# A change to a kernel

A Trainium2 kernel in raw Bass. Each change is traced through the code before it is run; then its result is given, and at the end why.

## The inputs

From the reference program:

~~~python
D_MODEL = 2048
BATCH = 1
SEQ = 256
DEPTH = 1
D_MIX = D_MODEL
D_CONV = D_MIX // 2
D_ATT = D_MIX - D_CONV
HEAD_DIM = 64
N_HEADS = D_ATT // HEAD_DIM
CONV_WIDTH = 31
IDX_HEADS = 16
IDX_DIM = 64
TOPK_MAX = 256
Q_BLOCK = 128
REL_BUCKETS = 32
REL_MAX_DIST = 128
PEER_HEADS = 8
PEER_KEYS = 128
PEER_N = PEER_KEYS * PEER_KEYS
PEER_DKEY = 256
PEER_TOPK = 16
PEER_BLOCK = 128
LN_EPS = 1e-5
ALPHA = (2.0 * DEPTH) ** 0.25
BETA = (8.0 * DEPTH) ** -0.25
COL_GLU = 2 * D_CONV
COL_Q = D_ATT
COL_K = D_ATT
COL_V = D_ATT
COL_QIDX = IDX_HEADS * IDX_DIM
COL_KIDX = IDX_DIM
COL_WIDX = IDX_HEADS
D_IN = COL_GLU + COL_Q + COL_K + COL_V + COL_QIDX + COL_KIDX + COL_WIDX
SPLITS = (COL_GLU,
          COL_GLU + COL_Q,
          COL_GLU + COL_Q + COL_K,
          COL_GLU + COL_Q + COL_K + COL_V,
          COL_GLU + COL_Q + COL_K + COL_V + COL_QIDX,
          COL_GLU + COL_Q + COL_K + COL_V + COL_QIDX + COL_KIDX)
_drawn_inputs = setup_inputs
def setup_inputs(seed: int = 0) -> dict:
    key = jax.random.key(seed)
    ks = jax.random.split(key, 24)
    f32 = jnp.float32
    sd = D_MODEL ** -0.5
    def nrm(k, shape, s):
        return jax.random.normal(k, shape, f32) * s
    x = jax.random.normal(ks[0], (BATCH, SEQ, D_MODEL), f32)
    w_in = jnp.concatenate([
        nrm(ks[1], (DEPTH, D_MODEL, COL_GLU), sd),
        nrm(ks[2], (DEPTH, D_MODEL, COL_Q), sd),
        nrm(ks[3], (DEPTH, D_MODEL, COL_K), sd),
        nrm(ks[4], (DEPTH, D_MODEL, COL_V), sd * BETA),
        nrm(ks[5], (DEPTH, D_MODEL, COL_QIDX), sd),
        nrm(ks[6], (DEPTH, D_MODEL, COL_KIDX), sd),
        nrm(ks[7], (DEPTH, D_MODEL, COL_WIDX), sd),
    ], axis=-1)
    w_out = nrm(ks[8], (DEPTH, D_MIX, D_MODEL), BETA * D_MIX ** -0.5)
    b_out = nrm(ks[9], (DEPTH, D_MODEL), 0.01)
    dw_w = nrm(ks[10], (DEPTH, CONV_WIDTH, D_CONV), CONV_WIDTH ** -0.5)
    dw_b = nrm(ks[11], (DEPTH, D_CONV), 0.01)
    conv_ln_g = 1.0 + nrm(ks[12], (DEPTH, D_CONV), 0.01)
    conv_ln_b = nrm(ks[13], (DEPTH, D_CONV), 0.01)
    rel_bias = nrm(ks[14], (REL_BUCKETS, N_HEADS), 0.5)
    ln1_g = 1.0 + nrm(ks[15], (DEPTH, D_MODEL), 0.01)
    ln1_b = nrm(ks[16], (DEPTH, D_MODEL), 0.01)
    peer_wq = nrm(ks[17], (DEPTH, D_MODEL, PEER_HEADS * PEER_DKEY), sd)
    peer_sub_keys = nrm(ks[18], (DEPTH, PEER_HEADS, 2, PEER_KEYS, PEER_DKEY // 2), (PEER_DKEY // 2) ** -0.5)
    peer_u = nrm(ks[19], (DEPTH, PEER_N, D_MODEL), sd)
    peer_v = nrm(ks[20], (DEPTH, PEER_N, D_MODEL), BETA)
    ln2_g = 1.0 + nrm(ks[21], (DEPTH, D_MODEL), 0.01)
    ln2_b = nrm(ks[22], (DEPTH, D_MODEL), 0.01)
    return {"x": x, "w_in": w_in, "w_out": w_out, "b_out": b_out,
            "dw_w": dw_w, "dw_b": dw_b, "conv_ln_g": conv_ln_g, "conv_ln_b": conv_ln_b,
            "rel_bias": rel_bias, "ln1_g": ln1_g, "ln1_b": ln1_b,
            "peer_wq": peer_wq, "peer_sub_keys": peer_sub_keys,
            "peer_u": peer_u, "peer_v": peer_v, "ln2_g": ln2_g, "ln2_b": ln2_b}
def setup_inputs(seed=0):
    import zlib
    import numpy as np
    out = dict(_drawn_inputs(seed))
    spreads = {}
    factors = {'dw_b': 3.054, 'conv_ln_g': 4.06, 'conv_ln_b': 4.456, 'ln2_g': 5.523, 'ln2_b': 5.651}
    for name, (base, spread) in spreads.items():
        noise = np.random.default_rng([zlib.crc32(name.encode()), seed]).standard_normal(out[name].shape)
        drawn = base * np.exp(spread * noise) if base else spread * noise
        out[name] = __import__('jax').numpy.asarray(drawn.astype(out[name].dtype))
    for name, factor in factors.items():
        out[name] = (out[name] * factor).astype(out[name].dtype)
    return out
~~~

## The kernel

This version passes the check below. Parts that the changes do not touch are left out, as marked.

~~~python
from contextlib import ExitStack
import concourse.bass as bass
import numpy as np
from concourse import mybir
# ... lines 5 to 10 stand in the diff
P = 128
D = 2048
S = 256
TI = S // P
KC = D // P
DC = D // 2
CC = DC // P
TAPS = 31
HD = 64
NH = 16
# ... lines 21 to 23 left out
PH = 8
PK = 128
TOP = 16
SLOTS = PH * TOP
EPS = 1e-5
ALPHA = 2.0 ** 0.25
NEG = -1.0e30
FILL = -1.0e37
TAKEN = -3.0e38
UNIT = 2048
RING = 4
U_IDX, U_GLU, U_V, U_QK, U_OUT, U_WQ, U_END = 0, 8, 24, 32, 48, 64, 80
KWCOL = P + NH
SKEW = S + P - 1
G = 4
RG = 2
GROUPS = SLOTS // G
def layer(nc, xT, x_tok, w_stream, w_kw, w_sub, conv_p, cln, bucket1h, rel_bias,
          b_out, ln1_col, ln_rows, u_tab, v_tab, out):
    with ExitStack() as ctx:
        def sb(name, shape, dt=F32):
            return ctx.enter_context(nc.sbuf_tensor(name, shape, dt))
        def sem(name):
            return ctx.enter_context(nc.semaphore(name))
        psum = ctx.enter_context(nc.psum_tensor("psum", [P, 8, 512], F32))
# ... lines 49 to 86 stand in the diff
        mean_w = sb("mean_w", [P, P])
        ones_row = sb("ones_row", [1, P])
        iota_i = sb("iota_i", [P, TI * TOP * TOP], I32)
        iota_f = sb("iota_f", [P, TI * TOP * TOP])
        onehot = sb("onehot", [BUCKETS, SKEW])
        relb = sb("relb", [BUCKETS, NH])
        dist_row = sb("dist_row", [NH, SKEW])
        conv_sb = sb("conv_sb", [P, CC * (TAPS + 1)])
        conv_c = sb("conv_c", [P, TAPS + 1])
        cln_sb = sb("cln_sb", [P, 2 * CC])
        ln1c = sb("ln1c", [P, 2 * KC])
        eps = sb("eps", [P, 1])
        kidxT = sb("kidxT", [P, S])
        widx = sb("widx", [P, TI * NH])
        qidx = [tmp("attention", S) for k in range(2)]
        rel = [tmp("attention", 2 * (S + P)).rearrange("p (j s) -> p j s", j=2) for k in range(2)]
        acc = [tmp("attention", P), tmp("attention", S)]
        acc_b = [tmp("attention", P), tmp("attention", S)]
        best8 = [sb("best8_0", [P, 8]), sb("best8_1", [P, 8])]
        mask = [tmp("attention", P), tmp("attention", S)]
# ... lines 107 to 123 left out
        sw = [tmp("peer", TI * PK).rearrange("p (i k) -> p i k", i=TI) for k in range(2)]
        sw2 = tmp("peer", TI * PK).rearrange("p (i k) -> p i k", i=TI)
# ... lines 126 to 136 left out
        gsum = sb("gsum", [P, TI * PH])
        ginv = sb("ginv", [P, TI * PH])
        eid = sb("eid", [P, TI, SLOTS], I32)
        eslot = [sb(f"eslot{k}", [P, G], I32) for k in range(RG)]
        dots = [sb(f"dots{k}", [P, G]) for k in range(RG)]
# ... lines 142 to 149 stand in the diff
        pool_const = sem("pool_const")
        causal = sem("causal")
        dve_step = sem("dve_step")
        w_used = sem("w_used")
        kw_done, kw_copied = sem("kw_done"), sem("kw_copied")
        qidx_copied, score_done, relu_done, idx_added = (sem(n) for n in ("qidx_copied", "score_done", "relu_done", "idx_added"))
        row_done, row_copied, flip_done, bias_copied = (sem(n) for n in ("row_done", "row_copied", "flip_done", "bias_copied"))
        iota_done = sem("iota_done")
        scored, masked = sem("scored"), sem("masked")
        sig_done, glu_done, conv_done = sem("sig_done"), sem("glu_done"), sem("conv_done")
        v_copied = sem("v_copied")
        mean_done, centred, squared, var_done, sd_done, normed, conv_out = (
            sem(n) for n in ("mean_done", "centred", "squared", "var_done", "sd_done", "normed", "conv_out"))
        qk_copied, logit_done, logit_read, max_done, exp_done = (
# ... lines 164 to 169 stand in the diff
        gate_sub, gate_exp, picked = sem("gate_sub"), sem("gate_exp"), sem("picked")
        eslot_done = sem("eslot_done")
        u_in = [sem(f"u_in{k}") for k in range(RG * G)]
        v_in = [sem(f"v_in{k}") for k in range(RG * G)]
        dots_done, gelu_done, diag_done, y_done = (sem(n) for n in ("dots_done", "gelu_done", "diag_done", "y_done"))
        var2, sd2, res_done = sem("var2"), sem("sd2"), sem("res_done")
        passed = {e: sem(f"passed_{e}") for e in ("pe", "act", "dve", "pool")}
        block = ctx.enter_context(nc.Block())
# ... lines 178 to 191 stand in the diff
            sp.wait_ge(out_done, 16 * TI)
        @block.gpsimd
        def _(pool):
            pool.memset(ident[:, :], 0.0)
            pool.memset(ident_a[:, :], 0.0)
            pool.memset(flip[:, :], 0.0)
            pool.memset(mean_w[:, :], 1.0 / DC)
            pool.memset(ones_row[:, :], 1.0)
            pool.memset(eps[:, :], EPS)
            pool.iota(iota_i[:, :].rearrange("p (r j) -> p r j", j=TOP), [[0, TI * TOP], [1, TOP]], channel_multiplier=0).then_inc(pool_const, 1)
            pool.wait_ge(pool_const, 1)
            pool.affine_select(out=ident[:, :], in_=ident[:, :], compare_op=ALU.not_equal, fill=1.0,
                               base=0, pattern=[[-1, P]], channel_multiplier=1)
            pool.affine_select(out=ident_a[:, :], in_=ident_a[:, :], compare_op=ALU.not_equal, fill=ALPHA,
# ... lines 206 to 226 stand in the diff
            pool.wait_ge(picked, 1)
            for i in range(TI):
                with pool.Fori(0, GROUPS // RG) as r:
                    for k in range(RG):
                        g = r * RG + (k + i * GROUPS)
                        pool.wait_ge(dots_done, g + 1)
                        pool.wait_ge(y_done, g + 1)
                        pool.sem_inc(passed["pool"], 1)
                        pool.tensor_copy(eslot[k][:, :], eid[:, i, bass.ds((r * RG + k) * G, G)]).then_inc(eslot_done, 1)
                        pool.wait_ge(eslot_done, g + 1)
                        pool.sem_inc(passed["pool"], 1)
                        for tab, dst, land in ((u_tab, u_ring, u_in), (v_tab, v_ring, v_in)):
                            for j in range(G):
                                pool.indirect_dma_start(
                                    dst[k * G + j], None, tab,
                                    bass.IndirectOffsetOnAxis(ap=eslot[k][:, j:j + 1], axis=0),
# ... lines 243 to 268 stand in the diff
                for i in range(TI):
                    for j in range(2):
                        n = (i + 1) * P
                        last = pe.matmul(ps[2 + 2 * j + k % 2][:, span(i)],
                                         qidx[k % 2][j * HD:(j + 1) * HD, i * P:(i + 1) * P],
                                         kidxT[j * HD:(j + 1) * HD, 0:n], start=True, stop=True)
                last.then_inc(score_done, 1)
            with pe.Fori(0, CC // RING) as r:
# ... lines 277 to 283 stand in the diff
            pe.wait_ge(skew_in, 16)
# ... lines 285 to 291 stand in the diff
                for k in range(2):
# ... lines 293 to 308 stand in the diff
            for c in range(CC):
                last = pe.matmul(ps[7][:, 0:S], mean_w[:, :], convT[:, c, :], start=c == 0, stop=c == CC - 1)
# ... lines 311 to 318 stand in the diff
                for i in range(TI):
                    n = (i + 1) * P
                    for j in range(2):
# ... lines 322 to 332 left out
            def values(hp):
                pe.wait_ge(pt_copied, hp * 2 + 2)
                pe.wait_ge(att_done, hp + 1)
                for i in range(TI):
                    for j in range(2):
                        for b in range(i + 1):
                            last = pe.matmul(ps[6][:, (2 * i + j) * HD:(2 * i + j + 1) * HD],
                                             pT[i][:, (j * (i + 1) + b) * P:(j * (i + 1) + b + 1) * P],
                                             v_sb[:, b, bass.ds(hp * P + j * HD, HD)], start=b == 0, stop=b == i)
                last.then_inc(pv_done, 1)
            pe.wait_ge(glu_done, CC + 2)
            qk(0, 0)
# ... lines 345 to 351 stand in the diff
                    hp = r * 2 + (k + 1)
                    qk(hp, 1 - k)
                    turn(hp - 1)
# ... lines 355 to 362 left out
            pe.wait_ge(att_done, CC + 1)
            for m in range(4):
                for c in range(2):
                    for i in range(TI):
# ... lines 367 to 393 stand in the diff
                                            x1[:, i, (2 * m + c) * P:(2 * m + c + 1) * P], ident[:, :])
                last.then_inc(xn_turned, 1)
            def key_scores(u, k):
                pe.wait_ge(qc_copied, u + 3)
                pe.wait_ge(key_copied, u + 1)
                for i in range(TI):
# ... lines 400 to 413 stand in the diff
            for i in range(TI):
                pe.wait_ge(x1_done, i + 1)
                if i == 0:
                    pe.wait_ge(key_copied, 2 * PH + 2)
                for n in range(4):
                    pe.matmul(ps[4 * i + n][:, :], ident_a[:, :], x1[:, i, n * 512:(n + 1) * 512], start=True, stop=False,
                              skip_group_check=True)
                with pe.Fori(0, GROUPS // RG) as r:
                    for k in range(RG):
                        g = r * RG + (k + i * GROUPS)
                        pe.wait_ge(diag_done, g + 1)
                        for j in range(G):
                            pe.wait_ge(v_in[k * G + j], r * 16 + (16 + 16 * i * GROUPS // RG))
                            for n in range(4):
                                last = pe.matmul(ps[4 * i + n][:, :], diag[k][:, j, :], v_ring[k * G + j][:, n * 512:(n + 1) * 512],
# ... lines 429 to 431 left out
        def _(act):
            act.dma_start(relb[:, :], rel_bias).then_inc(small_in, 16)
            act.dma_start(onehot[:, :], bucket1h).then_inc(small_in, 16)
            act.dma_start(conv_sb[:, :], conv_p).then_inc(small_in, 16)
            act.dma_start(cln_sb[:, :], cln).then_inc(small_in, 16)
            act.dma_start(ln1c[:, 0:KC], ln1_col[0]).then_inc(small_in, 16)
            act.dma_start(ln1c[:, KC:2 * KC], ln1_col[1]).then_inc(small_in, 16)
            act.sem_inc(qidx_copied, 2)
            act.sem_inc(relu_done, 2)
            act.sem_inc(qc_copied, 2)
            act.sem_inc(key_copied, 2)
            act.wait_ge(row_done, 1)
            act.activation(dist_row[:, :], ps[7][0:NH, 0:SKEW], ACT.Copy).then_inc(row_copied, 1)
            act.wait_ge(row_copied, 1)
# ... lines 446 to 451 stand in the diff
            def relu(u):
                b = u % 2
                act.wait_ge(score_done, u + 1)
                if u >= 2:
                    act.wait_ge(idx_added, u - 1)
                for j in range(2):
# ... lines 458 to 463 stand in the diff
                act.activation(qidx[u % 2][:, :], ps[u % 2][:, 0:S], ACT.Copy).then_inc(qidx_copied, 1)
                if u % RING:
                    relu(u - 1)
                if u % RING == RING - 1:
                    relu(u)
            for n in range(8):
# ... lines 470 to 486 stand in the diff
                act.wait_ge(w_used, hp * 2 + (U_QK + 2))
                act.activation(kT[:, :], ps[1][:, 0:S], ACT.Copy).then_inc(qk_copied, 1)
            def exps(hp, b):
                act.wait_ge(max_done, hp + 1)
                for i in range(TI):
                    for j in range(2):
                        a = 2 * i + j
                        act.activation(lg[i][:, j, :], lg[i][:, j, :], ACT.Exp, bias=nm[:, a:a + 1],
                                       accum_out=rsum[b][:, a:a + 1]).then_inc(exp_done, 1)
            def pt_copy(hp):
                act.wait_ge(turned, hp + 1)
# ... lines 498 to 538 stand in the diff
                act.activation(qc[u % 2][:, :], ps[u % 2][:, 0:S], ACT.Copy).then_inc(qc_copied, 1)
                if u % RING:
                    key_copy(u - 1)
                if u % RING == RING - 1:
# ... lines 543 to 545 left out
            def gelus(first, last, i):
                with act.Fori(first, last) as r:
                    for k in range(RG):
                        act.wait_ge(dots_done, r * RG + (k + i * GROUPS + 1 + RG))
                        act.activation(gel[k][:, :], dots[k][:, :], ACT.Gelu).then_inc(gelu_done, 1)
            def sd_rows(i):
                act.wait_ge(var2, i + 1)
                act.activation(sd[:, i:i + 1], mv[:, i, 1:2], ACT.Sqrt, bias=eps[:, :]).then_inc(sd2, 1)
            gelus(0, GROUPS // RG, 0)
            gelus(0, 2, 1)
            sd_rows(0)
            gelus(2, GROUPS // RG, 1)
            sd_rows(1)
        @block.vector
        def _(dve):
# ... lines 561 to 565 left out
            dve.sem_inc(glu_done, 2)
            dve.sem_inc(dots_done, RG)
            dve.sem_inc(y_done, RG)
            dve.sem_inc(att_done, 1)
            dve.sem_inc(pv_done, 1)
            dve.memset(cbuf[:, :], 0.0)
            for i in range(TI):
# ... lines 573 to 580 stand in the diff
                        h = i * NH + 2 * u + j
                        last = dve.scalar_tensor_tensor(out=acc[i][:, :], in0=rel[u % 2][:, j, span(i)], scalar=widx[:, h:h + 1],
                                                        in1=acc[i][:, :], op0=ALU.mult, op1=ALU.add)
# ... lines 584 to 587 left out
            for i in range(TI):
                dve.sem_inc(scored, 1)
            dve.wait_ge(causal, TI)
            a, b = acc, acc_b
# ... lines 592 to 599 left out
            for i in range(TI):
                dve.tensor_scalar(mask[i][:, :], a[i][:, :], TAKEN / 2, NEG, ALU.is_gt, ALU.mult).then_inc(masked, 1)
            dve.wait_ge(small_in, 16 * 6)
            for c in range(CC):
                dve.wait_ge(sig_done, c + 1)
                dve.tensor_copy(conv_c[:, :], conv_sb[:, c * (TAPS + 1):(c + 1) * (TAPS + 1)])
                dve.tensor_tensor(cbuf[:, TAPS - 1:], ps[2 * (c % 2)][:, 0:S], sig[c % 2][:, :], ALU.mult).then_inc(glu_done, 1)
                dve.wait_ge(glu_done, c + 3)
                link(dve.tensor_scalar(cacc[:, :], cbuf[:, 0:S], conv_c[:, 0:1], conv_c[:, TAPS:TAPS + 1], ALU.mult, ALU.add))
                for t in range(1, TAPS - 1):
                    link(dve.scalar_tensor_tensor(out=cacc[:, :], in0=cbuf[:, t:t + S], scalar=conv_c[:, t:t + 1],
                                                  in1=cacc[:, :], op0=ALU.mult, op1=ALU.add))
# ... lines 612 to 617 stand in the diff
            last.then_inc(centred, 1)
            def softmax_in(hp):
                dve.wait_ge(logit_done, hp + 1)
                for i in range(TI):
                    last = dve.tensor_tensor(lg[i][:, :, :], psum[:, 2:4, span(i)],
                                             bias[:, 2 * hp:2 * hp + 2, P - i * P:S], ALU.add)
                last.then_inc(logit_read, 1)
                dve.wait_ge(logit_read, hp + 1)
                for i in range(TI):
                    for j in range(2):
                        last = dve.tensor_tensor_reduce(lg[i][:, j, :], lg[i][:, j, :], mask[i][:, :], 1.0, -3.4e38,
                                                        ALU.add, ALU.max, mx[:, 2 * i + j:2 * i + j + 1])
                link(last)
                dve.tensor_scalar(nm[:, :], mx[:, :], -1.0, None, ALU.mult).then_inc(max_done, 1)
            def heads_out(hp):
                dve.wait_ge(pv_done, hp + 2)
                link(dve.reciprocal(rinv[:, :], rsum[hp % 2][:, :]))
                dve.tensor_tensor(att[:, :, hp * P:(hp + 1) * P].rearrange("p i (j d) -> p i j d", j=2),
                                  ps[6][:, 0:4 * HD].rearrange("p (i j d) -> p i j d", i=2, j=2),
                                  rinv[:, :].rearrange("p (i j o) -> p i j o", i=2, o=1).to_broadcast([P, 2, 2, HD]),
                                  ALU.mult).then_inc(att_done, 1)
            dve.wait_ge(bias_copied, 8)
            dve.wait_ge(causal, 2 * TI)
            softmax_in(0)
            dve.wait_ge(sd_done, 1)
            link(dve.reciprocal(cacc[:, :], rstd_c[:, :]))
            dve.wait_ge(squared, 1)
# ... lines 645 to 657 stand in the diff
                                             op0=ALU.mult, op1=ALU.add).then_inc(mix_read, 1)
                dve.wait_ge(mix_read, TI * (n + 1))
                for i in range(TI):
                    last = dve.bn_stats(stats[:, 4 * i + n, :], x1[:, i, n * 512:(n + 1) * 512])
# ... lines 662 to 664 left out
            last.then_inc(var1, 1)
            dve.wait_ge(sd1, 1)
# ... lines 667 to 673 stand in the diff
            for i in range(TI):
                dve.tensor_tensor(x1[:, i, :], x1[:, i, :], rows[:, 1, :], ALU.add).then_inc(x1_done, 1)
# ... lines 676 to 690 left out
            for u in range(2 * PH):
# ... lines 692 to 697 left out
                link(dve.tensor_tensor(cand[:, :, :].rearrange("p i (a b) -> p i a b", a=TOP),
                                       val[0][:, :, :].rearrange("p i (a o) -> p i a o", o=1).to_broadcast([P, TI, TOP, TOP]),
                                       val[1][:, :, :].rearrange("p i (o b) -> p i o b", o=1).to_broadcast([P, TI, TOP, TOP]), ALU.add))
# ... lines 701 to 710 left out
                for q in range(2):
                    last = dve.tensor_tensor(hit[q][:, :, :], posf[q][:, :].rearrange("p (r o) -> p r o", o=1).to_broadcast([P, TI * TOP, TOP]),
# ... lines 713 to 724 left out
            dve.sem_inc(picked, 1)
            gate_v = gate[:, :, :].rearrange("p i (h r) -> p (i h) r", h=PH)
            link(dve.tensor_copy(gsum[:, :], gate_v[:, :, 0]))
            dve.tensor_tensor(gate_v, gate_v, gsum[:, :].rearrange("p (a o) -> p a o", o=1).to_broadcast([P, TI * PH, TOP]),
                              ALU.subtract).then_inc(gate_sub, 1)
# ... lines 730 to 733 left out
            def experts(first, last, i):
                with dve.Fori(first, last) as r:
                    for k in range(RG):
                        g = r * RG + (k + i * GROUPS)
                        for j in range(G):
                            s = k * G + j
                            dve.wait_ge(u_in[s], r * 16 + (16 + 16 * i * GROUPS // RG))
# ... lines 741 to 749 left out
            def norm_out(i):
                dve.wait_ge(y_done, RG + GROUPS * (i + 1))
# ... lines 752 to 758 left out
                dve.wait_ge(row2_in, 32)
# ... lines 760 to 764 left out
                dve.tensor_tensor(res, res, rows[:, 1, :], ALU.add).then_inc(res_done, 1)
# ... lines 766 to 777 left out
def kernel(x, w_in, w_out, b_out, dw_w, dw_b, conv_ln_g, conv_ln_b, rel_bias,
# ... lines 779 to 787 left out
    def cols(v, n):
# ... lines 789 to 794 left out
    kw = np.concatenate([k_i, k_i, w_i], 1).reshape(KC, P, KWCOL).transpose(1, 0, 2)
# ... lines 796 to 823 left out
~~~

## The check

Each version is built for the chip and then run in the instruction-level simulator with its race detector on. The run must end, and the outputs must be finite and agree with the reference within bounds. A version can fail by a data race, a semaphore race, a deadlock, NaN or inf, wrong values, a read of memory that it has not written, or a refusal by the build. The simulator fills memory that was never written with NaN and refuses most reads of bytes that still belong to an earlier tile.

## Change 1, to the kernel above

~~~diff
--- before.py
+++ after.py
@@ -5,6 +5,7 @@
 F32 = mybir.dt.float32
 I32 = mybir.dt.int32
 U32 = mybir.dt.uint32
+F32R = mybir.dt.float32r
 ALU = mybir.AluOpType
 ACT = mybir.ActivationFunctionType
 AX = mybir.AxisListType
@@ -49,38 +50,40 @@
         ps = [psum[:, i, :] for i in range(8)]
         def span(i):
             return slice(0, S) if i else slice(S, S + P)
-        region = sb("region", [P, 2 * RG * G * D])
-        place = [0]
-        def part(cols):
-            place[0] += cols
-            assert place[0] <= 2 * RG * G * D
-            return region[:, place[0] - cols:place[0]]
+        KB = 1024
+        arena0 = (nc.sbuf_base + 63) // 64 * 64
+        arena = sb("arena", [P, (160 * KB + 64) // 4])
+        spot = {"x_hi": 0, "x_lo": 16, "w_lo": 32, "w_hi": 64, "bias": 96, "cat_hi": 112, "rows": 128, "x1": 144}
+        def put(name, where, shape, dt=F32, plus=0):
+            return nc.alloc_sbuf_tensor_at(name, shape, dt, offset=arena0 + (spot[where] + plus) * KB)[:]
+        xh = put("xT_hi", "x_hi", [P, KC, S], F32R)
+        xl = put("xT_lo", "x_lo", [P, KC, S], F32R)
+        b_row = put("b_row", "x_hi", [1, D])
+        w_raw = [put(f"w_raw{k}", "w_lo", [P, UNIT], plus=8 * k) for k in range(RING)]
+        w_lo = [put(f"w_lo{k}", "w_lo", [P, UNIT], F32R, plus=8 * k) for k in range(RING)]
+        w_hi = [put(f"w_hi{k}", "w_hi", [P, UNIT], F32R, plus=8 * k) for k in range(RING)]
+        x_raw = put("xT_raw", "bias", [P, KC, S])
+        bias = put("bias", "bias", [P, NH, S])
+        sub = put("sub", "bias", [P, 2 * PH * PK])
+        x1c = [put(f"x1T_chunks{k}", "bias", [P, 2 * S], plus=8 + 2 * k) for k in range(2)]
+        skew = put("skew", "cat_hi", [P, NH, S])
+        sq = put("conv_sq", "cat_hi", [P, CC, S], plus=8)
+        cat_h = put("catT_hi", "cat_hi", [P, 2 * CC, S], F32R)
+        kw = put("kw", "rows", [P, KC, KWCOL])
+        convT = put("convT", "rows", [P, CC, S], plus=8)
+        cat_l = put("catT_lo", "rows", [P, 2 * CC, S], F32R)
+        rows = put("ln_rows_sb", "rows", [P, 2, D])
+        v_sb = put("v_sb", "x1", [P, TI, DC])
+        att = put("att", "x1", [P, TI, DC], plus=8)
+        x1 = put("x1", "x1", [P, TI, D])
+        u_ring = [put(f"u_row{k}", "x_hi", [P, D], plus=8 * k) for k in range(RG * G)]
+        v_ring = [put(f"v_row{k}", "w_hi", [P, D], plus=8 * k) for k in range(RG * G)]
         scratch = sb("scratch", [P, 6560])
         at = {"attention": 0, "peer": 0}
         def tmp(half, cols):
             at[half] += cols
             assert at[half] <= 6560
             return scratch[:, at[half] - cols:at[half]]
-        x_cols = part(KC * S)
-        xT_sb = x_cols.rearrange("p (c t) -> p c t", c=KC)
-        ring = [part(UNIT) for _ in range(RING)]
-        bias = part(NH * S).rearrange("p (h s) -> p h s", h=NH)
-        v_sb = part(TI * DC).rearrange("p (b c) -> p b c", b=TI)
-        att = part(TI * DC).rearrange("p (i c) -> p i c", i=TI)
-        cat_cols = part(2 * CC * S)
-        catT = cat_cols.rearrange("p (c t) -> p c t", c=2 * CC)
-        skew = cat_cols.rearrange("p (h s) -> p h s", h=NH)
-        conv_cols = part(CC * S)
-        convT = conv_cols.rearrange("p (c t) -> p c t", c=CC)
-        sq_cols = part(CC * S)
-        kw_cols = part(KC * KWCOL)
-        kw = kw_cols.rearrange("p (c n) -> p c n", c=KC)
-        sub = kw_cols[:, 0:2 * PH * PK]
-        b_row = sq_cols[0:1, :]
-        u_ring = [region[:, k * D:(k + 1) * D] for k in range(RG * G)]
-        v_ring = [region[:, (RG * G + k) * D:(RG * G + k + 1) * D] for k in range(RG * G)]
-        x1 = sb("x1", [P, TI, D])
-        rows = sb("ln_rows_sb", [P, 2, D])
         ident = sb("ident", [P, P])
         ident_a = sb("ident_alpha", [P, P])
         flip = sb("flip", [P, P])
@@ -142,8 +145,15 @@
         gel = [sb(f"gel{k}", [P, G]) for k in range(RG)]
         diag = [tmp("peer", G * P).rearrange("p (j t) -> p j t", j=G) for k in range(RG)]
         row_scratch = nc.dram_tensor("dist_rows", (NH, SKEW), F32, kind="Internal").ap()
-        x_in, kw_in, small_in, row_in, sub_in, b_in, row2_in = (
-            sem(n) for n in ("x_in", "kw_in", "small_in", "row_in", "sub_in", "b_in", "row2_in"))
+        x_split = sem("x_split")
+        hi_done = sem("hi_done")
+        lo_pool, lo_dve = sem("lo_pool"), sem("lo_dve")
+        x_hi_done = sem("x_hi_done")
+        att_lo, cat_lo, x1c_done, x1h_done = sem("att_lo"), sem("cat_lo"), sem("x1c_done"), sem("x1h_done")
+        x_in = [sem(f"x_in{q}") for q in range(4)]
+        kw_in, small_in, row_in, sub_in, b_in, row2_in = (
+            sem(n) for n in ("kw_in", "small_in", "row_in", "sub_in", "b_in", "row2_in"))
+        row1_in = sem("row1_in")
         w_in = [sem(f"w_in{k}") for k in range(RING)]
         row_out, skew_in = sem("row_out"), sem("skew_in")
         out_done = sem("out_done")
@@ -164,6 +174,7 @@
             sem(n) for n in ("qk_copied", "logit_done", "logit_read", "max_done", "exp_done"))
         turned, pt_copied, pv_done, att_done = sem("turned"), sem("pt_copied"), sem("pv_done"), sem("att_done")
         att_turned, att_copied, mix_read = sem("att_turned"), sem("att_copied"), sem("mix_read")
+        mix_done = sem("mix_done")
         var1, sd1, xn_done, xn_turned, x1T_done, x1_done = (
             sem(n) for n in ("var1", "sd1", "xn_done", "xn_turned", "x1T_done", "x1_done"))
         qc_copied, key_done, key_copied, key_used = (sem(n) for n in ("qc_copied", "key_done", "key_copied", "key_used"))
@@ -178,14 +189,14 @@
         @block.sync
         def _(sp):
             for q in range(4):
-                sp.dma_start(xT_sb[:, 4 * q:4 * q + 4, :], xT[:, 4 * q:4 * q + 4, :]).then_inc(x_in, 16)
+                sp.dma_start(x_raw[:, 4 * q:4 * q + 4, :], xT[:, 4 * q:4 * q + 4, :]).then_inc(x_in[q], 16)
             sp.dma_start(kw, w_kw).then_inc(kw_in, 16)
             for k in range(RING):
-                sp.dma_start(ring[k], w_stream[k]).then_inc(w_in[k], 16)
+                sp.dma_start(w_raw[k], w_stream[k]).then_inc(w_in[k], 16)
             with sp.Fori(1, U_END // RING) as r:
                 for k in range(RING):
                     sp.wait_ge(w_used, r * RING + (k - RING + 1))
-                    sp.dma_start(ring[k], w_stream[bass.ds(r * RING + k, 1)].rearrange("a p n -> (a p) n")).then_inc(w_in[k], 16)
+                    sp.dma_start(w_raw[k], w_stream[bass.ds(r * RING + k, 1)].rearrange("a p n -> (a p) n")).then_inc(w_in[k], 16)
             for i in range(TI):
                 sp.wait_ge(res_done, i + 1)
                 sp.dma_start(out[i * P:(i + 1) * P, :], x1[:, i, :]).then_inc(out_done, 16)
@@ -206,21 +217,40 @@
                                base=0, pattern=[[-1, P]], channel_multiplier=1)
             pool.affine_select(out=flip[:, :], in_=flip[:, :], compare_op=ALU.not_equal, fill=1.0,
                                base=-(P - 1), pattern=[[1, P]], channel_multiplier=1).then_inc(pool_const, 1)
-            pool.wait_ge(w_used, 2)
-            pool.dma_start(x1[:, :, :], x_tok.rearrange("(i p) d -> p i d", p=P)).then_inc(row_in, 16)
+            def lower(n, u, k):
+                pool.wait_ge(hi_done, u + 1)
+                pool.tensor_tensor(w_lo[k], w_raw[k], w_hi[k].bitcast(F32), ALU.subtract).then_inc(lo_pool, 1)
+            def cut(ready, ts, fill, n):
+                for i in range(TI):
+                    pool.wait_ge(ready, i + 1)
+                    pool.affine_select(out=ts[i], in_=ts[i], compare_op=ALU.is_ge, fill=fill,
+                                       base=i * P, pattern=[[-1, (i + 1) * P]], channel_multiplier=1).then_inc(causal, 1)
+            for m in range(2):
+                lower(m, U_GLU + m, m)
+            cut(scored, acc, FILL, 0)
+            for m in range(2, 4):
+                lower(m, U_GLU + m, m)
+            with pool.Fori(1, 4) as r:
+                for k in range(RING):
+                    lower(r * RING + k, r * RING + (U_GLU + k), k)
+            cut(masked, mask, NEG, TI)
+            with pool.Fori(0, 4) as r:
+                for k in range(RING):
+                    lower(r * RING + (16 + k), r * RING + (U_QK + k), k)
+            pool.wait_ge(w_used, U_OUT)
+            pool.dma_start(b_row, b_out).then_inc(b_in, 16)
+            pool.wait_ge(logit_read, CC)
+            pool.dma_start(sub, w_sub).then_inc(sub_in, 16)
+            pool.wait_ge(att_turned, 4)
+            pool.dma_start(x1, x_tok.rearrange("(i p) d -> p i d", p=P)).then_inc(row_in, 16)
+            for k in range(RING):
+                lower(32 + k, U_WQ + k, k)
+            pool.wait_ge(w_used, U_WQ)
             for k in range(2):
-                pool.dma_start(rows[:, k, :], ln_rows[k:k + 1, :].to_broadcast([P, D])).then_inc(row_in, 16)
-            pool.dma_start(sub[:, :], w_sub).then_inc(sub_in, 16)
-            for i in range(TI):
-                pool.wait_ge(scored, i + 1)
-                pool.affine_select(out=acc[i][:, :], in_=acc[i][:, :], compare_op=ALU.is_ge, fill=FILL,
-                                   base=i * P, pattern=[[-1, (i + 1) * P]], channel_multiplier=1).then_inc(causal, 1)
-            for i in range(TI):
-                pool.wait_ge(masked, i + 1)
-                pool.affine_select(out=mask[i][:, :], in_=mask[i][:, :], compare_op=ALU.is_ge, fill=NEG,
-                                   base=i * P, pattern=[[-1, (i + 1) * P]], channel_multiplier=1).then_inc(causal, 1)
-            pool.wait_ge(var_done, 1)
-            pool.dma_start(b_row, b_out).then_inc(b_in, 16)
+                pool.dma_start(rows[:, k, :], ln_rows[k:k + 1, :].to_broadcast([P, D])).then_inc(row1_in, 16)
+            with pool.Fori(1, 4) as r:
+                for k in range(RING):
+                    lower(r * RING + (32 + k), r * RING + (U_WQ + k), k)
             pool.wait_ge(x1_done, TI)
             for k in range(2):
                 pool.dma_start(rows[:, k, :], ln_rows[k + 2:k + 3, :].to_broadcast([P, D])).then_inc(row2_in, 16)
@@ -243,26 +273,32 @@
                                 ).then_inc(land[k * G + j], 16)
         @block.tensor
         def _(pe):
-            def unit_in(u, k):
-                pe.wait_ge(w_in[k], (u - k) * (16 // RING) + 16)
-            def project(u, k, dst, cols):
-                unit_in(u, k)
-                w = ring[k].rearrange("p (c n) -> p c n", c=KC)
+            def unit_in(lo, n):
+                pe.wait_ge(lo, n + 1)
+            def exact(dst, a, b, first, last):
+                pe.matmul(dst, a[0], b[0], start=first, stop=False)
+                pe.matmul(dst, a[0], b[1], start=False, stop=False)
+                return pe.matmul(dst, a[1], b[0], start=False, stop=last)
+            def project(k, dst, lo, n):
+                unit_in(lo, n)
+                w = [t[k].rearrange("p (c n) -> p c n", c=KC) for t in (w_hi, w_lo)]
                 for c in range(KC):
-                    last = pe.matmul(dst, w[:, c, :], cols[:, c, :], start=c == 0, stop=c == KC - 1)
+                    last = exact(dst, [t[:, c, :] for t in w], [xh[:, c, :], xl[:, c, :]], c == 0, c == KC - 1)
                 last.then_inc(w_used, 1)
             pe.wait_ge(small_in, 16 * 6)
             pe.matmul(ps[7][0:NH, 0:SKEW], relb[:, :], onehot[:, :], start=True, stop=True).then_inc(row_done, 1)
-            pe.wait_ge(x_in, 64)
+            for q in range(4):
+                pe.wait_ge(x_in[q], 16)
             pe.wait_ge(kw_in, 16)
             for c in range(KC):
-                pe.matmul(ps[0][:, 0:S], kw[:, c, 0:P], xT_sb[:, c, :], start=c == 0, stop=c == KC - 1)
+                pe.matmul(ps[0][:, 0:S], kw[:, c, 0:P], x_raw[:, c, :], start=c == 0, stop=c == KC - 1)
             for i in range(TI):
                 for c in range(KC):
-                    last = pe.matmul(ps[1][:, i * NH:(i + 1) * NH], xT_sb[:, c, i * P:(i + 1) * P], kw[:, c, P:KWCOL],
+                    last = pe.matmul(ps[1][:, i * NH:(i + 1) * NH], x_raw[:, c, i * P:(i + 1) * P], kw[:, c, P:KWCOL],
                                      start=c == 0, stop=c == KC - 1)
             last.then_inc(kw_done, 1)
             pe.wait_ge(kw_copied, 2)
+            pe.wait_ge(x_split, 4)
             def index_scores(u, k):
                 pe.wait_ge(qidx_copied, u + 3)
                 pe.wait_ge(relu_done, u + 1)
@@ -277,7 +313,7 @@
                 for k in range(RING):
                     u = r * RING + k
                     pe.wait_ge(qidx_copied, u + 1)
-                    project(u, k, ps[k % 2][:, 0:S], xT_sb)
+                    project(k, ps[k % 2][:, 0:S], lo_dve, u)
                     if k:
                         index_scores(u - 1, k - 1)
                 index_scores(r * RING + (RING - 1), RING - 1)
@@ -285,7 +321,7 @@
             pe.wait_ge(pool_const, 2)
             for n in range(8):
                 pe.wait_ge(bias_copied, max(n - 1, 0))
-                pe.matmul(ps[6 + n % 2][:, :], flip[:, :], cat_cols[:, n * 512:(n + 1) * 512],
+                pe.matmul(ps[6 + n % 2][:, :], flip[:, :], skew[:, 2 * n:2 * n + 2, :].rearrange("p h s -> p (h s)"),
                           start=True, stop=True).then_inc(flip_done, 1)
             pe.wait_ge(relu_done, CC + 2)
             with pe.Fori(0, CC // 2) as r:
@@ -293,16 +329,16 @@
                     pe.wait_ge(glu_done, r * 2 + (k + 1))
                     for part_ in range(2):
                         s = 2 * k + part_
-                        project(r * RING + (U_GLU + s), s, ps[s][:, 0:S], xT_sb)
+                        project(s, ps[s][:, 0:S], lo_pool, r * RING + s)
             pe.wait_ge(bias_copied, 8)
             for n in range(2):
                 for q in range(RING):
-                    unit_in(U_V + n * RING + q, q)
-                    w = ring[q].rearrange("p (c n) -> p c n", c=4)
+                    unit_in(lo_dve, 8 + n * RING + q)
+                    w = [t[q].rearrange("p (c n) -> p c n", c=4) for t in (w_hi, w_lo)]
                     for c in range(4):
                         for i in range(TI):
-                            last = pe.matmul(ps[4 + 2 * n + i][:, :], xT_sb[:, 4 * q + c, i * P:(i + 1) * P], w[:, c, :],
-                                             start=q + c == 0, stop=q + c == 6)
+                            last = exact(ps[4 + 2 * n + i], [t[:, 4 * q + c, i * P:(i + 1) * P] for t in (xh, xl)],
+                                         [t[:, c, :] for t in w], q + c == 0, q + c == 6)
                     last.then_inc(w_used, 1)
             pe.wait_ge(conv_done, CC)
             pe.wait_ge(v_copied, 4)
@@ -311,8 +347,8 @@
             last.then_inc(mean_done, 1)
             def qk(hp, k):
                 pe.wait_ge(qk_copied, hp * 2)
-                project(hp * 2 + U_QK, 2 * k, ps[0][:, 0:S], xT_sb)
-                project(hp * 2 + (U_QK + 1), 2 * k + 1, ps[1][:, 0:S], xT_sb)
+                project(2 * k, ps[0][:, 0:S], lo_pool, hp * 2 + 16)
+                project(2 * k + 1, ps[1][:, 0:S], lo_pool, hp * 2 + 17)
             def logits(hp):
                 pe.wait_ge(qk_copied, hp * 2 + 2)
                 pe.wait_ge(logit_read, hp)
@@ -345,7 +381,7 @@
             logits(0)
             pe.wait_ge(squared, 1)
             for c in range(CC):
-                last = pe.matmul(ps[7][:, 0:S], mean_w[:, :], sq_cols[:, c * S:(c + 1) * S], start=c == 0, stop=c == CC - 1)
+                last = pe.matmul(ps[7][:, 0:S], mean_w[:, :], sq[:, c, :], start=c == 0, stop=c == CC - 1)
             last.then_inc(var_done, 1)
             with pe.Fori(0, 3) as r:
                 for k in range(2):
@@ -367,27 +403,28 @@
                         last = pe.transpose(ps[2 + m][:, (2 * c + i) * P:(2 * c + i + 1) * P],
                                             att[:, i, (2 * m + c) * P:(2 * m + c + 1) * P], ident[:, :])
                 last.then_inc(att_turned, 1)
-            pe.wait_ge(b_in, 16)
             for n in range(4):
                 bank = 6 if n % 2 else 0
                 pe.wait_ge(mix_read, max(n - 1, 0) * TI)
-                for i in range(TI):
-                    pe.matmul(ps[bank + i][:, :], ones_row[:, :], b_row[:, n * 512:(n + 1) * 512], start=True, stop=False)
                 for q in range(RING):
-                    unit_in(U_OUT + n * RING + q, q)
+                    unit_in(lo_dve, 16 + n * RING + q)
                     if n == 0 and q == 0:
-                        pe.wait_ge(conv_out, CC)
+                        pe.wait_ge(cat_lo, CC)
                     if n == 0 and q == 2:
-                        pe.wait_ge(att_copied, 4)
-                    w = ring[q].rearrange("p (c n) -> p c n", c=4)
+                        pe.wait_ge(att_lo, 4)
+                    w = [t[q].rearrange("p (c n) -> p c n", c=4) for t in (w_hi, w_lo)]
                     for c in range(4):
                         for i in range(TI):
-                            last = pe.matmul(ps[bank + i][:, :], catT[:, 4 * q + c, i * P:(i + 1) * P], w[:, c, :],
-                                             start=False, stop=q + c == 6)
+                            last = exact(ps[bank + i], [t[:, 4 * q + c, i * P:(i + 1) * P] for t in (cat_h, cat_l)],
+                                         [t[:, c, :] for t in w], q + c == 0, False)
                     last.then_inc(w_used, 1)
+                pe.wait_ge(b_in, 16)
+                for i in range(TI):
+                    last = pe.matmul(ps[bank + i], ones_row[:, :], b_row[:, n * 512:(n + 1) * 512], start=False, stop=True)
+                last.then_inc(mix_done, 1)
             pe.wait_ge(xn_done, 2)
             for m in range(KC // 2):
-                pe.wait_ge(x1T_done, max(2 * (m - 3), 0))
+                pe.wait_ge(x1c_done, max(m - 3, 0))
                 for c in range(2):
                     for i in range(TI):
                         last = pe.transpose(ps[2 + m % 4][:, (2 * c + i) * P:(2 * c + i + 1) * P],
@@ -400,14 +437,14 @@
                     last = pe.matmul(ps[2 + k % 2][:, i * PK:(i + 1) * PK], qc[k % 2][:, i * P:(i + 1) * P],
                                      sub[:, bass.ds(u * PK, PK)], start=True, stop=True)
                 last.then_inc(key_done, 1)
-            pe.wait_ge(x1T_done, KC)
+            pe.wait_ge(x1T_done, KC // 2)
             pe.wait_ge(mix_read, 8)
             pe.wait_ge(sub_in, 16)
             with pe.Fori(0, 2 * PH // RING) as r:
                 for k in range(RING):
                     u = r * RING + k
                     pe.wait_ge(qc_copied, u + 1)
-                    project(u + U_WQ, k, ps[k % 2][:, 0:S], xT_sb)
+                    project(k, ps[k % 2][:, 0:S], lo_pool, u + 32)
                     if k:
                         key_scores(u - 1, k - 1)
                 key_scores(r * RING + (RING - 1), RING - 1)
@@ -446,6 +483,18 @@
             act.dma_start(row_scratch, dist_row[:, :]).then_inc(row_out, 16)
             act.wait_ge(row_out, 16)
             act.dma_start(skew, bass.AP(tensor=row_scratch.tensor, offset=0, ap=[[1, P], [SKEW, NH], [1, S]])).then_inc(skew_in, 16)
+            def upper(u, k):
+                act.wait_ge(w_in[k], (u - k) * (16 // RING) + 16)
+                if not isinstance(u, int) or u >= RING:
+                    act.wait_ge(w_used, u - (RING - 1))
+                    if not isinstance(u, int):
+                        act.sem_inc(passed["act"], 1)
+                act.activation(w_hi[k], w_raw[k], ACT.Copy).then_inc(hi_done, 1)
+            for q in range(4):
+                act.wait_ge(x_in[q], 16)
+                act.activation(xh[:, 4 * q:4 * q + 4, :], x_raw[:, 4 * q:4 * q + 4, :], ACT.Copy).then_inc(x_hi_done, 1)
+            upper(0, 0)
+            upper(1, 1)
             act.wait_ge(kw_done, 1)
             act.activation(kidxT[:, :], ps[0][:, 0:S], ACT.Copy).then_inc(kw_copied, 1)
             act.activation(widx[:, :], ps[1][:, 0:TI * NH], ACT.Copy).then_inc(kw_copied, 1)
@@ -458,6 +507,7 @@
                     last = act.activation(rel[b][:, j, :], ps[2 + 2 * j + b][:, 0:S + P], ACT.Relu)
                 last.then_inc(relu_done, 1)
             for u in range(CC):
+                upper(u + 2, (u + 2) % RING)
                 act.wait_ge(w_used, U_IDX + u + 1)
                 if u >= 2:
                     act.wait_ge(score_done, u - 1)
@@ -470,17 +520,23 @@
                 act.wait_ge(flip_done, n + 1)
                 act.activation(bias[:, 2 * n:2 * n + 2, :].rearrange("p h s -> p (h s)"), ps[6 + n % 2][:, :], ACT.Copy).then_inc(bias_copied, 1)
             for c in range(CC):
+                upper(U_GLU + 2 * c + 2, (2 * c + 2) % RING)
+                upper(U_GLU + 2 * c + 3, (2 * c + 3) % RING)
                 act.wait_ge(w_used, U_GLU + 2 * c + 2)
                 if c >= 2:
                     act.wait_ge(glu_done, c - 1 + 2)
                 act.activation(sig[c % 2][:, :], ps[2 * (c % 2) + 1][:, 0:S], ACT.Sigmoid).then_inc(sig_done, 1)
             for n in range(2):
+                for q in range(RING):
+                    upper(U_V + RING * n + 2 + q, (2 + q) % RING)
                 act.wait_ge(w_used, U_V + RING * (n + 1))
                 for i in range(TI):
                     act.activation(v_sb[:, i, n * 512:(n + 1) * 512], ps[4 + 2 * n + i][:, :], ACT.Copy).then_inc(v_copied, 1)
             act.wait_ge(centred, 1)
-            act.activation(sq_cols, conv_cols, ACT.Square).then_inc(squared, 1)
-            def qk_copy(hp):
+            act.activation(sq.rearrange("p c t -> p (c t)"), convT.rearrange("p c t -> p (c t)"), ACT.Square).then_inc(squared, 1)
+            def qk_copy(hp, k):
+                upper(hp * 2 + (U_QK + 2), (2 * k + 2) % RING)
+                upper(hp * 2 + (U_QK + 3), (2 * k + 3) % RING)
                 act.wait_ge(w_used, hp * 2 + (U_QK + 1))
                 act.wait_ge(logit_done, hp)
                 act.activation(qT[:, :], ps[0][:, 0:S], ACT.Copy, scale=HD ** -0.5).then_inc(qk_copied, 1)
@@ -498,41 +554,44 @@
                 act.wait_ge(pv_done, hp + 1)
                 act.activation(pT[0][:, :], ps[4][:, 0:2 * P], ACT.Copy).then_inc(pt_copied, 1)
                 act.activation(pT[1][:, :], ps[5][:, :], ACT.Copy).then_inc(pt_copied, 1)
-            qk_copy(0)
+            qk_copy(0, 0)
             exps(0, 0)
             act.wait_ge(var_done, 1)
             act.activation(rstd_c[:, :], ps[7][:, 0:S], ACT.Sqrt, bias=eps[:, :]).then_inc(sd_done, 1)
             act.wait_ge(normed, 1)
             for c in range(CC):
-                act.activation(catT[:, c, :], convT[:, c, :], ACT.Silu, scale=cln_sb[:, c:c + 1],
+                act.activation(convT[:, c, :], convT[:, c, :], ACT.Silu, scale=cln_sb[:, c:c + 1],
                                bias=cln_sb[:, CC + c:CC + c + 1]).then_inc(conv_out, 1)
+            act.wait_ge(conv_out, CC)
+            act.activation(cat_h[:, 0:CC, :], convT, ACT.Copy).then_inc(conv_out, 1)
             with act.Fori(0, 3) as r:
                 for k in range(2):
                     hp = r * 2 + (k + 1)
-                    qk_copy(hp)
+                    qk_copy(hp, 1 - k)
                     pt_copy(hp - 1)
                     exps(hp, 1 - k)
-            qk_copy(7)
+            qk_copy(7, 1)
             pt_copy(6)
             exps(7, 1)
             pt_copy(7)
             for m in range(4):
                 act.wait_ge(att_turned, m + 1)
-                act.activation(catT[:, CC + 2 * m:CC + 2 * m + 2, :].rearrange("p c t -> p (c t)"), ps[2 + m][:, :], ACT.Copy).then_inc(att_copied, 1)
+                act.activation(cat_h[:, CC + 2 * m:CC + 2 * m + 2, :].rearrange("p c t -> p (c t)"), ps[2 + m], ACT.Copy).then_inc(att_copied, 1)
+            for u in range(U_OUT + 2, U_WQ + 2):
+                upper(u, u % RING)
             act.wait_ge(var1, 1)
             act.activation(sd[:, :], mv[:, :, 1], ACT.Sqrt, bias=eps[:, :]).then_inc(sd1, 1)
             for m in range(KC // 2):
-                act.wait_ge(xn_turned, m + 1)
-                for c in range(2):
-                    kc = 2 * m + c
-                    act.activation(xT_sb[:, kc, :], ps[2 + m % 4][:, c * S:(c + 1) * S], ACT.Identity,
-                                   scale=ln1c[:, kc:kc + 1], bias=ln1c[:, KC + kc:KC + kc + 1]).then_inc(x1T_done, 1)
+                act.wait_ge(x1c_done, m + 1)
+                act.activation(xh[:, 2 * m:2 * m + 2, :].rearrange("p c t -> p (c t)"), x1c[m % 2], ACT.Copy).then_inc(x1h_done, 1)
             def key_copy(u):
                 act.wait_ge(key_done, u + 1)
                 if u >= 2:
                     act.wait_ge(key_used, u - 1)
                 act.activation(sw[u % 2][:, :, :].rearrange("p i k -> p (i k)"), ps[2 + u % 2][:, 0:TI * PK], ACT.Copy).then_inc(key_copied, 1)
             for u in range(2 * PH):
+                if U_WQ + u + 2 < U_END:
+                    upper(U_WQ + u + 2, (u + 2) % RING)
                 act.wait_ge(w_used, U_WQ + u + 1)
                 if u >= 2:
                     act.wait_ge(key_done, u - 1)
@@ -573,8 +632,20 @@
                 dve.memset(acc[i][:, :], 0.0)
             dve.wait_ge(pool_const, 1)
             link(dve.tensor_copy(iota_f[:, :], iota_i[:, :]))
+            def lower(u):
+                k = u % RING
+                dve.wait_ge(hi_done, u + 1)
+                dve.tensor_tensor(w_lo[k], w_raw[k], w_hi[k].bitcast(F32), ALU.subtract).then_inc(lo_dve, 1)
+            for q in range(4):
+                dve.wait_ge(x_hi_done, q + 1)
+                dve.tensor_tensor(xl[:, 4 * q:4 * q + 4, :], x_raw[:, 4 * q:4 * q + 4, :], xh[:, 4 * q:4 * q + 4, :].bitcast(F32),
+                                  ALU.subtract).then_inc(x_split, 1)
+            lower(0)
+            lower(1)
             dve.wait_ge(kw_copied, 2)
             for u in range(CC):
+                if u + 2 < CC:
+                    lower(u + 2)
                 dve.wait_ge(relu_done, 2 + u + 1)
                 for j in range(2):
                     for i in range(TI):
@@ -612,6 +683,8 @@
                 dve.scalar_tensor_tensor(out=convT[:, c, :], in0=cbuf[:, TAPS - 1:], scalar=conv_c[:, TAPS - 1:TAPS],
                                          in1=cacc[:, :], op0=ALU.mult, op1=ALU.add).then_inc(conv_done, 1)
                 dve.wait_ge(conv_done, c + 1)
+            for u in range(U_V, U_QK):
+                lower(u)
             dve.wait_ge(mean_done, 1)
             for c in range(CC):
                 last = dve.tensor_tensor(convT[:, c, :], convT[:, c, :], ps[7][:, 0:S], ALU.subtract)
@@ -645,13 +718,28 @@
             for c in range(CC):
                 last = dve.tensor_tensor(convT[:, c, :], convT[:, c, :], cacc[:, :], ALU.mult)
             last.then_inc(normed, 1)
+            dve.wait_ge(conv_out, CC + 1)
+            dve.tensor_tensor(cat_l[:, 0:CC, :], convT, cat_h[:, 0:CC, :].bitcast(F32), ALU.subtract).then_inc(cat_lo, CC)
             for hp in range(1, CC):
                 softmax_in(hp)
                 heads_out(hp - 1)
+            lower(U_OUT)
+            lower(U_OUT + 1)
             heads_out(CC - 1)
-            dve.wait_ge(row_in, 16 * 3)
+            for m in range(4):
+                dve.wait_ge(att_copied, m + 1)
+                if m == 0:
+                    dve.wait_ge(cat_lo, CC)
+                c0 = CC + 2 * m
+                dve.tensor_tensor(cat_l[:, c0:c0 + 2, :].rearrange("p c t -> p (c t)"), ps[2 + m],
+                                  cat_h[:, c0:c0 + 2, :].rearrange("p c t -> p (c t)").bitcast(F32), ALU.subtract).then_inc(att_lo, 1)
             for n in range(4):
-                dve.wait_ge(w_used, U_OUT + RING * (n + 1))
+                for q in range(RING):
+                    if U_OUT + RING * n + q + 2 < U_WQ:
+                        lower(U_OUT + RING * n + q + 2)
+                if n == 0:
+                    dve.wait_ge(row_in, 16)
+                dve.wait_ge(mix_done, n + 1)
                 for i in range(TI):
                     x_n = x1[:, i, n * 512:(n + 1) * 512]
                     dve.scalar_tensor_tensor(out=x_n, in0=x_n, scalar=ALPHA, in1=ps[(6 if n % 2 else 0) + i][:, :],
@@ -667,7 +755,18 @@
             link(dve.reciprocal(rstd[:, :], sd[:, :]))
             for i in range(TI):
                 dve.tensor_scalar(x1[:, i, :], x1[:, i, :], mv[:, i, 0:1], rstd[:, i:i + 1], ALU.subtract, ALU.mult).then_inc(xn_done, 1)
-            dve.wait_ge(xn_turned, KC // 2)
+            for m in range(KC // 2):
+                t = x1c[m % 2]
+                dve.wait_ge(xn_turned, m + 1)
+                for c in range(2):
+                    kc = 2 * m + c
+                    last = dve.tensor_scalar(t[:, c * S:(c + 1) * S], ps[2 + m % 4][:, c * S:(c + 1) * S],
+                                             ln1c[:, kc:kc + 1], ln1c[:, KC + kc:KC + kc + 1], ALU.mult, ALU.add)
+                last.then_inc(x1c_done, 1)
+                dve.wait_ge(x1h_done, m + 1)
+                dve.tensor_tensor(xl[:, 2 * m:2 * m + 2, :].rearrange("p c t -> p (c t)"), t,
+                                  xh[:, 2 * m:2 * m + 2, :].rearrange("p c t -> p (c t)").bitcast(F32), ALU.subtract).then_inc(x1T_done, 1)
+            dve.wait_ge(row1_in, 32)
             for i in range(TI):
                 last = dve.tensor_tensor(x1[:, i, :], x1[:, i, :], rows[:, 0, :], ALU.mult)
             link(last)
~~~

### Trace

1. Hunks in diff order.
- `F32R` is added.
- `region` (128 KiB), `x1` (16) and `rows` (16) become one `arena` of 160 KiB + 64 bytes, with named tensors at fixed offsets.
- New semaphores: `x_split`, `hi_done`, `lo_pool`, `lo_dve`, `x_hi_done`, `att_lo`, `cat_lo`, `x1c_done`, `x1h_done`, `row1_in`, `mix_done`. `x_in` becomes four.
- SP loads `x_raw` and `w_raw`.
- Pool gains `lower`; its DMAs for `b_row`, `sub`, `x1` and `rows` move.
- PE gains `exact` (three F32R products), and its waits move from `w_in` to `lo_pool`/`lo_dve`. The bias row now ends the output group.
- ACT gains `upper`, the `xh` and `cat_h` copies, and an in-place Silu on `convT`.
- DVE gains `lower`, the `xl` and `cat_l` subtractions, and the `x1c` chunks.

2. Space. 32768·4 + 16384 + 16384 = 163840 bytes went out; 163840 + 64 came in. The offset is rounded up by at most 63 bytes, so the last tensor (144 + 16 = 160 KiB) ends inside `arena`. Growth is 64 bytes.

3. Map in KiB: `xh` 0-16, `xl` 16-32, `w_raw`/`w_lo` 32-64, `w_hi` 64-96, `x_raw`/`bias` 96-112, `sub` 96-104, `x1c` 104-108, `skew`/`cat_h` 112-128, `sq` 120-128, `kw` 128-137 (16·144·4 = 9216 bytes), `convT` 136-144, `cat_l` and `rows` 128-144, `v_sb` 144-152, `att` 152-160, `x1` 144-160. `kw` and `convT` share one KiB. Can a convolution write meet a `kw` read? DVE passes `dve.wait_ge(kw_copied, 2)` before the convolutions, and ACT copies only after `kw_done`. Closed.

4. Does `bias` overwrite `x_raw` early? Its readers are PE (`kw_done`), ACT itself and DVE (`x_split`). ACT writes `bias` after `flip_done`, which PE raises after `pe.wait_ge(x_split, 4)`. Ordered.

5. The upper half of `cat_h` lies on `sq`. PE's last `sq` read raises `var_done`, and ACT waits for it before Silu. The lower half lies on `skew`, whose readers raise `flip_done` to 8, waited on by ACT. The upper half of `cat_l` lies on `convT`, read by ACT's copy (`conv_out` 9, waited on) and by DVE's own subtraction, closed by `dve.wait_ge(cat_lo, CC)` at `m == 0`.

6. Moved DMAs.
- `b_row` (bytes of `xh`) waits `w_used` 48, when all QK units have been read. ACT rewrites `xh` only after `x1c_done`, which follows `mix_done` 4, the last `b_row` read.
- `sub` waits `logit_read` 8: `softmax_in` raises it once per head pair, eight in all, so `bias` is dead.
- `x1` waits `att_turned` 4; `v_sb` and `att` have no later reader.
- `rows` waits `w_used` 64, after the last `cat_l` read.
- The expert rings cover 0-128, written after `picked`, which follows the key scores and every projection.

7. Does `upper` visit every unit once, in order? Calls give 0, 1; then 2..9; GLU 10..25 (c = 7: 24, 25); V 26..33; `qk_copy` 34..49; the range 50..65; the key loop 66..79. Eighty, ascending. Slots in `qk_copy`: hp 0 gives unit 34, slot 2; hp 1 gives unit 36, `(2*1+2) % 4` = 0; hp 7 gives 48, slot 0. The `w_in` value for 48 is 48·4 + 16 = 208, the 13th load of that slot. Correct.

8. `lower` counts. DVE: units 0-7 as 0-7, 24-31 as 8-15, 48-63 as 16-31; PE asks `8 + n*RING + q` and `16 + n*RING + q`. Pool: GLU 0-15, QK 16-31, WQ 32-47; PE asks `r*RING + s`, `hp*2 + 16`, `u + 32`. All agree.

9. The reload of slot k by unit u waits `w_used` u−3, so PE has read unit u−4, which itself waited for `lower`, which waited for `upper`. The in-place `w_lo[k]` over `w_raw[k]` is element for element after `hi_done`. `w_hi` is rewritten only after `w_used` u−3 as well.

10. Deadlock, index phase. ACT trip u=3: `upper(5)` needs `w_used` 2, then `w_used` 4; unit 3 needs DVE `lower(3)`, done in DVE trip 1 after `relu(0)`, which ACT issued in trip 1. No cycle.
GLU: Pool lowers units 8, 9, then `cut(scored)`, which needs only DVE's index phase. Units 10, 11 follow, with their uppers issued at c=0. `cut(masked)` comes after all sixteen, while DVE needs `causal` 4 only at `softmax_in(0)`. V: ACT's `upper(28)` needs unit 24, whose upper was at c=7 and whose lower follows the convolutions, whose last `sig_done` precedes it on ACT.

11. Output phase. DVE `lower(53)` needs `upper(53)`, so `w_used` 50: units 48, 49 were lowered before `heads_out(CC - 1)`. PE n=2 needs `mix_read` 2, from DVE n=0, which waits `mix_done` 1, units 48..51 and `b_in`. Pool issues `b_in` at `w_used` 48. n=3 lowers 62 and 63 only. No cycle.

12. The Pool tail: `lower` of 66, 67 precedes the `rows` DMA, and DVE waits `row1_in` 32. Does ACT reach `upper(67)` without DVE? It sits at key trip u=1, needs `w_used` 64, and follows unit 64, which needs `x1T_done` 8, raised before the `row1_in` wait. `key_used` is first needed for `key_copy(2)`. Closed.

13. PSUM. The mix uses banks 0, 1 and 6, 7. `att_lo` reads bank 2+m after `att_copied` m+1. The transposes into banks 2-5 wait `xn_done`, later on DVE, and for m≥4 `x1c_done` m−3, which covers the bank's previous reader. Groups start at `q + c == 0` and end with the bias row, one group per bank.

14. `x1c` slot m%2 is rewritten after `x1h_done` m−1 was passed, so ACT has read it. DVE's read of `t` follows `x1h_done`, hence `x1c_done`. `ln1c` is covered on DVE by `small_in` 96.

15. Operands. No Pool operand lies in PSUM; the inputs of the matmuls in `exact` are both F32R, written by ACT, DVE or Pool. The Trainium skill's DMA page treats a float32r destination as a cast, consistent with hi rounding and lo keeping the remainder; the dropped lo·lo term is small. `then_inc(cat_lo, CC)` raises by 8: the skill's overview says compute semaphores step by 1, while the language speaks of "can"; whether a builder objects is not shown.

16. Weighing. Counts, overlaps and wait cycles close. The riskiest access is `rows` and `cat_l` over `kw`/`convT`, closed by `cat_lo` and `pool.wait_ge(w_used, U_WQ)`. Residual risk lies in the increment of 8, F32R acceptance, and rounding in the top-k choices. A pass is expected.

Verdict before the run: it passes the check (chance of passing: 75 in 100).

### Result

The version passed the check.

## Why change 1 passed

A near version failed with a semaphore race:

~~~text
SemaphoreRace: Activation (I-2699) waits for semaphore $109 x_in >= 16, which can be met by SP (I-98) (incremented it to 16) and also by SP (I-101) (incremented it to 64): on hardware the wait may pass after either.
~~~

From that version to this one:

~~~diff
--- before.py
+++ after.py
@@ -151,6 +151,7 @@
         x_hi_done = sem("x_hi_done")
         att_lo, cat_lo, x1c_done, x1h_done = sem("att_lo"), sem("cat_lo"), sem("x1c_done"), sem("x1h_done")
-        x_in, kw_in, small_in, row_in, sub_in, b_in, row2_in = (
-            sem(n) for n in ("x_in", "kw_in", "small_in", "row_in", "sub_in", "b_in", "row2_in"))
+        x_in = [sem(f"x_in{q}") for q in range(4)]
+        kw_in, small_in, row_in, sub_in, b_in, row2_in = (
+            sem(n) for n in ("kw_in", "small_in", "row_in", "sub_in", "b_in", "row2_in"))
         row1_in = sem("row1_in")
         w_in = [sem(f"w_in{k}") for k in range(RING)]
@@ -189,5 +190,5 @@
         def _(sp):
             for q in range(4):
-                sp.dma_start(x_raw[:, 4 * q:4 * q + 4, :], xT[:, 4 * q:4 * q + 4, :]).then_inc(x_in, 16)
+                sp.dma_start(x_raw[:, 4 * q:4 * q + 4, :], xT[:, 4 * q:4 * q + 4, :]).then_inc(x_in[q], 16)
             sp.dma_start(kw, w_kw).then_inc(kw_in, 16)
             for k in range(RING):
@@ -287,5 +288,6 @@
             pe.wait_ge(small_in, 16 * 6)
             pe.matmul(ps[7][0:NH, 0:SKEW], relb[:, :], onehot[:, :], start=True, stop=True).then_inc(row_done, 1)
-            pe.wait_ge(x_in, 64)
+            for q in range(4):
+                pe.wait_ge(x_in[q], 16)
             pe.wait_ge(kw_in, 16)
             for c in range(KC):
@@ -490,5 +492,5 @@
                 act.activation(w_hi[k], w_raw[k], ACT.Copy).then_inc(hi_done, 1)
             for q in range(4):
-                act.wait_ge(x_in, 16 * (q + 1))
+                act.wait_ge(x_in[q], 16)
                 act.activation(xh[:, 4 * q:4 * q + 4, :], x_raw[:, 4 * q:4 * q + 4, :], ACT.Copy).then_inc(x_hi_done, 1)
             upper(0, 0)
~~~

The change starts to use `xT` quarter by quarter. Before it, PE alone waited, with `pe.wait_ge(x_in, 64)`, for the sum of all four loads, and a sum that needs every increment can be met in one way only. Now ACT copies each quarter of `x_raw` into `xh` as it lands. The near version did this on one semaphore, with `act.wait_ge(x_in, 16 * (q + 1))`.

Four loads are then in flight on one semaphore, and the first wait, for 16, can be met by any of them. The message names the first and the last count: the wait at 16 "can be met by SP (I-98) (incremented it to 16) and also by SP (I-101) (incremented it to 64)". ACT could copy quarter 0 before it had landed.

Here each load has its own semaphore: `.then_inc(x_in[q], 16)` on SP, `act.wait_ge(x_in[q], 16)` on ACT, and PE waits for all four in turn. Each wait has one producer. The message supplies the rule, and the skill's DMA page agrees: a DMA's 16 increments come from engines that finish independently, so with two DMAs in flight on one semaphore a wait for less than their total can pass early, and the page advises one semaphore per in-flight slot. On a chip the near version could read stale quarters (not run).

The trace in hindsight. The forecast was right. The place nearest to failure was passed over: step 1 notes "`x_in` becomes four", and no later step asks why, though step 16 names `rows` and `cat_l` as the riskiest access. The single-producer waits on `x_in[q]` were never tested.

Step 8's list and counts hold: DVE 8 + 8 + 16 = 32, Pool 16 + 16 + 16 = 48, 80 units in all. Step 7's 208 also recounts: 12·16 + 16.

The doubts over `then_inc(cat_lo, CC)` (steps 15 and 16) and F32R acceptance (step 16) are settled for this check by the pass; how a chip behaves is not shown. Steps 10 to 12 partly rest on left-out lines, such as `key_used` increments and `link`.

To carry over. When a wait for the total of several DMAs on one semaphore is split into waits for each DMA, check that each DMA in flight has its own semaphore, since a partial count does not tell which has landed.
